# Modulated sequence network with attention, gated convolution, state-space and feed-forward layers

A Trainium2 kernel in Tile, and a series of changes to it. Each change is traced through the code, then its result is given.

The kernel takes 512 tokens of width 1024 through `block1`, `feed_forward`, `even` and `odd`, which hold attention, pooling, convolution, state-space and gated layers. Large products run in split form: `wtile` and `split` turn an fp32 matrix into a high part and a remainder, and `mm3` adds three TensorE matmuls into one PSUM bank. ScalarE and VectorE evacuate the banks and do the elementwise work, and GPSIMD takes a few SBUF-only elementwise operations and splits. Python generators yield amounts of work, and `run`, `fill`, `weave` and the `Background` queue interleave independent chains when the program is built. Tiles come from tagged pools whose slot counts stand in tables such as `SB_A`; recorded reads and writes order the engines, and a slot passes to the next tile of its tag when all accesses to the old one are done.

## The inputs

The reference program's inputs, by name, type and shape:

~~~text
x: float32 [1, 512, 1024]
c: float32 [1, 1024]
w_ada: float32 [1, 1024, 6144]
b_ada: float32 [1, 6144]
g_mix_pre: float32 [1, 1024]
g_mix_post: float32 [1, 1024]
g_ff_pre: float32 [1, 1024]
g_ff_post: float32 [1, 1024]
w_in: float32 [1, 1024, 5640]
b_f: float32 [1, 8]
w_pool: float32 [1, 4, 64, 64]
pool_scale: float32 [1, 256]
conv_w: float32 [1, 3, 256]
w_branch: float32 [1, 1024, 1024]
w_out: float32 [1, 1024, 1024]
w_ff1: float32 [1, 1024, 4096]
w_ff2: float32 [1, 4096, 1024]
positions_2: int32 [1, 512]
a_norm_w_2: float32 [1, 1024]
a_w_in_2: float32 [1, 1024, 6160]
a_conv_w_2: float32 [1, 4, 2048]
a_conv_b_2: float32 [1, 2048]
a_dt_bias_2: float32 [1, 16]
a_a_log_2: float32 [1, 16]
a_d_skip_2: float32 [1, 16]
a_ssd_norm_w_2: float32 [1, 1024]
a_dw_w_2: float32 [1, 31, 1024]
a_dw_b_2: float32 [1, 1024]
a_ln_w_2: float32 [1, 1024]
a_ln_b_2: float32 [1, 1024]
a_w_out_2: float32 [1, 2048, 1024]
c_norm_w_2: float32 [1, 1024]
c_w_in_2: float32 [1, 1024, 4096]
c_q_norm_w_2: float32 [1, 64]
c_k_norm_w_2: float32 [1, 64]
c_lq1_2: float32 [1, 64]
c_lk1_2: float32 [1, 64]
c_lq2_2: float32 [1, 64]
c_lk2_2: float32 [1, 64]
c_subln_w_2: float32 [1, 128]
c_w_out_2: float32 [1, 1024, 1024]
~~~

## The kernel

This version passes the check below. Parts that the changes do not touch are left out, as marked.

~~~python
import math
from contextlib import ExitStack
from itertools import chain
import numpy as np
import concourse.bass as bass
import concourse.tile as tile
from concourse import mybir
F32 = mybir.dt.float32
F32R = mybir.dt.float32r
BF16 = mybir.dt.bfloat16
AF = mybir.ActivationFunctionType
ALU = mybir.AluOpType
AX = mybir.AxisListType
P = 128
S = 512
D = 1024
NT = S // P
KB = D // P
NEG = -1e30
RMS_EPS = 1e-6
_COLS = [
    ("c", 8), ("b_ada", 48), ("g_mix_pre", 8), ("g_mix_post", 8), ("g_ff_pre", 8), ("g_ff_post", 8),
# ... lines 23 to 25 left out
_ROWS = [("b_f", 8), ("a_dt_bias", 16), ("a_a_log", 16), ("a_d_skip", 16), ("c_q16", 16), ("c_k16", 16),
         ("c_lq1", 64), ("c_lk1", 64), ("c_lq2", 64), ("c_lk2", 64), ("inv", 8)]
LAM_INIT = 0.8 - 0.6 * math.exp(-0.3 * 1)
# ... lines 29 to 31 left out
_OFF = {}
# ... lines 33 to 35 left out
    _n += _w
NCOLS = _n
BACC = dict(dynamic_dma_scratch_size=1024)
MARKS = []
PS_A = {"g": 2, "s": 3, "p": 2, "o": 1}
PS_E = {"g": 2, "p": 2, "o": 2, "c": 2}
SB_A = {"t4": 4, "t2": 6, "ta": 9, "aa": 2}
SB_FF = {"t4": 4, "t2": 14, "aa": 1}
SB_E = {"t4": 3, "tc": 7, "ta": 5, "tk": 4, "u": 3, "tl": 3}
SB_O = {"t4": 2, "t2": 6, "ta": 12, "tk": 2}
NW = 3
LNAT = 5
POOLJ = ()
WANT = 5.4
TCKW = dict(schedule_with_timeline_sim=True)
class Background:
    def __init__(self):
        self.jobs, self.credit, self.rate = [], 0.0, 0.0
    def add(self, job):
        self.jobs.append(job)
    def keep(self, n):
        while len(self.jobs) > n:
            self.step()
    def step(self):
        if next(self.jobs[0], None) is None:
            self.jobs.pop(0)
    def pump(self, c):
        self.credit += c * self.rate
# ... lines 64 to 67 left out
BG = Background()
def run(gen):
    for c in gen:
        BG.pump(c)
def fill(gen, want):
    got = 0.0
    while got < want:
# ... lines 75 to 78 left out
        BG.pump(c)
def weave(main, filler):
    for want in main:
        fill(filler, want)
class Net:
    def __init__(self, ctx, tc, a):
        self.tc, self.nc, self.a = tc, tc.nc, a
        nc = self.nc
        pool = lambda name, **kw: ctx.enter_context(tc.tile_pool(name=name, bufs=1, **kw))
# ... lines 88 to 96 left out
    def mark(self, label):
        ins = self.nc.cur_bb.bb.instructions
        MARKS.append((int(ins[-1].name.split("-")[1]) + 1, label))
    def phase(self, psum, sbuf):
# ... lines 101 to 104 left out
        self.ps = en(self.tc.tile_pool(name="ps", bufs=1, space=bass.MemoryType.PSUM, reuse_waits="tile"))
        self.tp = en(self.tc.tile_pool(name="tp", bufs=1, reuse_waits="tile"))
        self.psn, self.sbn = psum, sbuf
    def low(self, n=4000):
        return self.tc.high_priority(offset=-n)
    def bank(self, tag="g"):
        return self.ps.tile([P, 512], F32, tag=tag, name=f"ps_{tag}", bufs=self.psn[tag])
    def a8(self, shape, dt=F32, name="a8"):
        return self.ap.tile(shape, dt, tag="a8", name=name, bufs=12)
    def t4(self, shape, dt=F32, name="t4"):
        return self.tp.tile(shape, dt, tag="t4", name=name, bufs=self.sbn["t4"])
    def t2(self, shape, dt=F32, name="t2", tag="t2"):
        return self.tp.tile(shape, dt, tag=tag, name=name, bufs=self.sbn[tag])
    def small(self, n, name, bufs=3):
        return self.sm.tile([P, n], F32, tag=name, name=name, bufs=bufs)
    def col(self, name, i=0, n=1):
        o, w = _OFF[name]
        assert i + n <= w
        return self.cols[:, o + i:o + i + n]
    def setup(self):
        nc, cp = self.nc, self.cp
        self.cols = cp.tile([P, NCOLS], F32, name="cols")
        nc.sync.dma_start(out=self.cols, in_=self.a["cols"])
        kc = cp.tile([P, 2 * P], F32, name="kc")
# ... lines 129 to 131 left out
        self.ones = cp.tile([P, P], F32, name="ones")
        nc.vector.memset(self.ones, 1.0)
        self.neghalf = cp.tile([P, 1], F32, name="neghalf")
        nc.vector.memset(self.neghalf, -0.5)
        self.masks = self.t2([P, 2 * P], name="masks")
        self.ident_bf = cp.tile([P, P], BF16, name="ident_bf")
        self.trineg_bf = cp.tile([P, P], BF16, name="trineg_bf")
        self.segneg_bf = cp.tile([P, P], BF16, name="segneg_bf")
# ... lines 140 to 145 left out
    def wtile(self, src, nk, ncol, extra=False, pool=False):
        nc = self.nc
        raw = self.wp.tile([P, nk, ncol], F32, tag="raw", name="raw", bufs=2)
        nc.sync.dma_start(out=raw, in_=src.rearrange("(k p) c -> p k c", p=P))
        if extra:
            hi, lo = (self.a8([P, nk, ncol], F32R, name=n) for n in ("whi_x", "wlo_x"))
        else:
            hi = self.wp.tile([P, nk, ncol], F32R, tag="whi", name="whi", bufs=NW)
            lo = self.wp.tile([P, nk, ncol], F32R, tag="wlo", name="wlo", bufs=NW)
        step = max(1, 1024 // ncol)
        for k0 in range(0, nk, step):
            sl = slice(k0, min(nk, k0 + step))
            self.split(raw[:, sl], hi[:, sl], lo[:, sl], pool)
        return hi, lo
    def split(self, full, hi, lo, pool=False):
        nc = self.nc
        nc.scalar.activation(out=hi, in_=full, func=AF.Copy)
        (nc.gpsimd if pool else nc.vector).tensor_tensor(out=lo, in0=full, in1=hi.bitcast(F32), op=ALU.subtract)
    def split_scaled(self, x, hi, lo, scale, bias=None):
        nc = self.nc
        if bias is None:
            nc.scalar.activation(out=hi, in_=x, func=AF.Copy, scale=scale)
            nc.vector.scalar_tensor_tensor(out=lo, in0=x, scalar=scale, in1=hi.bitcast(F32), op0=ALU.mult, op1=ALU.subtract)
            return
        nc.scalar.activation(out=hi, in_=x, func=AF.Identity, scale=scale, bias=bias)
        full = self.t2(list(x.shape), name="full")
        nc.vector.tensor_scalar(out=full, in0=x, scalar1=scale, scalar2=bias, op0=ALU.mult, op1=ALU.add)
        nc.vector.tensor_tensor(out=lo, in0=full, in1=hi.bitcast(F32), op=ALU.subtract)
    def mm3(self, out, lh, ll, rh, rl, first, last):
        nc = self.nc
        nc.tensor.matmul(out, lh, rh, start=first, stop=False)
        nc.tensor.matmul(out, lh, rl, start=False, stop=False)
        nc.tensor.matmul(out, ll, rh, start=False, stop=last)
    def gemm_f(self, out, w, c0, act, kbs, t0=0, t1=S, first=True, last=True):
        for n, kb in enumerate(kbs):
            hi, lo = act[0][kb // 4], act[1][kb // 4]
            self.mm3(out, w[0][:, n, c0:c0 + P], w[1][:, n, c0:c0 + P],
                     hi[:, kb % 4, t0:t1], lo[:, kb % 4, t0:t1],
                     first and n == 0, last and n == len(kbs) - 1)
            yield 0.65 * (t1 - t0) / S
    def gemm_t(self, out, ws, act, t, kbs, first=True, last=True):
        for n, kb in enumerate(kbs):
            hi, lo = act[0][kb // 4], act[1][kb // 4]
            wh, wl = ws[n // 4]
            self.mm3(out, hi[:, kb % 4, t * P:(t + 1) * P], lo[:, kb % 4, t * P:(t + 1) * P],
                     wh[:, n % 4], wl[:, n % 4], first and n == 0, last and n == len(kbs) - 1)
            yield 0.65
    def wt2(self, w, c0, base=0, extra=False, pool=False):
        return [self.wtile(w[base + i * 512:base + (i + 1) * 512, c0:c0 + 512], 4, 512, extra and i == 1, pool) for i in range(2)]
    def act_tiles(self, nk=8, name="h"):
        return ([self.a8([P, 4, S], F32R, name=f"{name}_hi") for _ in range(nk // 4)],
                [self.a8([P, 4, S], F32R, name=f"{name}_lo") for _ in range(nk // 4)])
    def rstd(self, ssq, n, eps=RMS_EPS, w=1):
        nc = self.nc
        ms = self.small(w, f"ms{w}")
        nc.vector.tensor_scalar(out=ms, in0=ssq, scalar1=1.0 / n, scalar2=eps, op0=ALU.mult, op1=ALU.add)
        r = self.small(w, f"rs{w}")
        nc.gpsimd.tensor_tensor(out=r, in0=ms, in1=self.neghalf.to_broadcast([P, w]), op=ALU.pow)
        return r
# ... lines 205 to 239 left out
    def ada_raw(self, j, half, wide=False):
        raw = self.a8([P, 4, 512], name="raw_a") if wide else self.wp.tile([P, 4, 512], F32, tag="raw", name="raw", bufs=2)
        self.nc.sync.dma_start(out=raw, in_=self.a["w_ada"][half * 512:(half + 1) * 512, j * 512:(j + 1) * 512]
                               .rearrange("(k p) c -> p k c", p=P))
        return raw
# ... lines 245 to 256 left out
    def ada_mod(self, j, pm):
        self.nc.vector.tensor_tensor(out=self.mod[:, 4 * j:4 * j + 4], in0=pm[:, 0:4], in1=self.col("b_ada", 4 * j, 4), op=ALU.add)
# ... lines 259 to 264 left out
    def pre_scale(self, which, g, i=0, n=8):
        s = self.cp.tile([P, n], F32, name=f"sc_{g}_{i}")
        self.nc.vector.scalar_tensor_tensor(out=s, in0=self.mod[:, 8 * which + i:8 * which + i + n], scalar=1.0,
                                            in1=self.col(g, i, n), op0=ALU.add, op1=ALU.mult)
        return s
    def gate_diag(self, which, g):
        nc = self.nc
        s = self.cp.tile([P, 8], F32, name=f"gt_{g}")
# ... lines 273 to 277 left out
    def gate_row(self, dg):
        nc = self.nc
        G = self.t4([P, D], name="G")
# ... lines 281 to 302 left out
    def block1(self):
# ... lines 304 to 315 left out
        self.csilu = self.cp.tile([P, 8], F32, name="csilu")
        nc.scalar.activation(out=self.csilu, in_=self.col("c", 0, 8), func=AF.Silu)
        self.mod = self.cp.tile([P, 48], F32, name="mod")
# ... lines 319 to 342 left out
        def modulate(hf):
            S_m = self.pre_scale(1, "g_mix_pre", hf * 4, 4)
            for f in range(4):
                self.split_scaled(xT[hf][:, f, :], h[0][hf][:, f, :], h[1][hf][:, f, :], S_m[:, f:f + 1],
                                  self.mod[:, hf * 4 + f:hf * 4 + f + 1])
# ... lines 348 to 411 left out
        sel = self.sm.tile([40, 8], F32R, name="sel")
        s32 = self.sm.tile([40, 8], F32, name="s32")
# ... lines 414 to 476 left out
    def gate_units(self, h, sg, jp=0):
        nc, a = self.nc, self.a
        for b in range(3):
            base = 2568 + b * 1024 + jp * 256
            w = self.wtile(a["w_in"][:, base:base + 256], 8, 256)
            if jp == 0 and b == 0:
                st = self.a8([P, 4, S], name="gate_a")
            for c in range(2):
                p = self.bank()
                yield from self.gemm_f(p, w, c * P, h, range(8))
                s = st[:, b * 2 + c, :] if jp == 0 and b < 2 else self.t2([P, S], name="gate", tag="ta" if jp else "t2")
                nc.scalar.activation(out=s, in_=p, func=AF.Tanh, scale=0.5)
                sg.append(s)
    def attention(self, q, k, v, cum, rows, sel, br):
        nc = self.nc
        its = [(j, e, i) for j in range(4) for e in range(2) for i in range(NT)]
        st = {}
        ncb, po, rinv, osb = {}, {}, {}, {}
        def bias(h):
            pn = self.bank("p")
            nc.tensor.matmul(pn, sel[:, h:h + 1].to_broadcast([40, P]), rows[0:40, :], start=True, stop=True)
            ncb[h] = self.t2([P, S], name="ncb", tag="ta")
            nc.scalar.activation(out=ncb[h], in_=pn, func=AF.Copy)
        def scores(n):
            j, e, i = its[n]
            h, nk, hp = 2 * j + e, (i + 1) * P, slice(e * 64, e * 64 + 64)
            if e == 0 and i == 0:
                rinv[j] = self.small(8, "rinv", 2)
            sc = self.bank("s")
            nc.tensor.matmul(sc[:, :nk], q[hp, j, i * P:nk], k[hp, j, :nk], start=True, stop=False)
            nc.tensor.matmul(sc[:, i * P:nk], self.ident_bf, self.trineg_bf, start=False, stop=True)
            lg = self.t2([P, S], name="lg", tag="ta")
            nc.vector.scalar_tensor_tensor(out=lg[:, :nk], in0=sc[:, :nk], scalar=cum[:, i * 8 + h:i * 8 + h + 1],
                                           in1=ncb[h][:, :nk], op0=ALU.add, op1=ALU.add)
            nm = self.small(1, "nm")
            nc.vector.tensor_reduce(out=nm, in_=lg[:, :nk], axis=AX.X, op=ALU.max, negate=True)
            sm = self.small(1, "sum")
            nc.scalar.activation(out=lg[:, :nk], in_=lg[:, :nk], func=AF.Exp, bias=nm, accum_out=sm)
            nc.vector.reciprocal(out=rinv[j][:, 2 * i + e:2 * i + e + 1], in_=sm)
            st[n] = lg
        def transp(n):
            j, e, i = its[n]
            nk = (i + 1) * P
            lg = st[n]
            pt = self.bank("p")
            for b in range(i + 1):
                nc.tensor.transpose(pt[:, b * P:(b + 1) * P], lg[:, b * P:(b + 1) * P], self.ident)
            pT = self.t2([P, S], name="pT", tag="ta")
            nc.scalar.activation(out=pT[:, :nk], in_=pt[:, :nk], func=AF.Copy)
            st[n] = pT
        def values(n):
# ... lines 528 to 532 left out
            for b in range(i + 1):
                nc.tensor.matmul(po[j][:, oc:oc + 64], pT[:, b * P:(b + 1) * P], v[:, b, h * 64:(h + 1) * 64],
                                 start=(b == 0), stop=(b == i))
            if e == 1 and i == NT - 1:
                o = self.t2([P, 8, 64], name="o", tag="ta")
                nc.vector.tensor_tensor(out=o, in0=po.pop(j).rearrange("p (a d) -> p a d", a=8),
                                        in1=rinv.pop(j).unsqueeze(2).to_broadcast([P, 8, 64]), op=ALU.mult)
                osb[j] = o
        def finish(j):
            o = osb.pop(j)
            pt = self.bank("p")
            for i in range(NT):
                nc.tensor.transpose(pt[:, i * P:(i + 1) * P], o[:, 2 * i:2 * i + 2, :].rearrange("p a d -> p (a d)"), self.ident)
            self.split(pt, br[0][0][:, j, :], br[1][0][:, j, :])
        N = len(its)
        bias(0)
        yield 1.0
        for m in range(N + 5):
            if m < N:
                scores(m)
                if its[m][2] == 2 and m // 4 + 1 < 8:
                    bias(m // 4 + 1)
            yield 0.65
            if 0 <= m - 2 < N:
                transp(m - 2)
            if 0 <= m - 3 < N:
                values(m - 3)
            if m - 5 >= 0 and (m - 5) % 8 == 7:
                finish((m - 5) // 8)
            yield 0.65
    def pool_mixer(self, h, br, outs):
        nc, a = self.nc, self.a
        wp = self.t2([P, 2, P], name="wpool")
# ... lines 566 to 572 left out
        for b in range(2):
# ... lines 574 to 579 left out
            for sh, p0, p1 in rngs:
                nx = self.t2([P, S], name="pw")
                if p0:
                    nc.vector.tensor_copy(out=nx[0:p0], in_=cur[0:p0])
                nc.vector.tensor_copy(out=nx[p0:p1, 0:sh], in_=cur[p0:p1, 0:sh])
                nc.vector.tensor_tensor(out=nx[p0:p1, sh:], in0=cur[p0:p1, sh:], in1=cur[p0:p1, :S - sh], op=ALU.add)
                cur = nx
            m = self.t2([P, S], name="pm")
            nc.vector.tensor_tensor(out=m, in0=cur, in1=inv[:, b, :], op=ALU.mult)
            nc.vector.tensor_tensor(out=m, in0=m, in1=u, op=ALU.subtract)
            outs.append((b, wp, m, br))
    def pool_out(self, outs):
        nc = self.nc
        for b, wp, m, br in outs:
            yield 0.9
            py = self.bank("p")
            nc.tensor.matmul(py, wp[:, b, :], m, start=True, stop=True)
            self.split_scaled(py, br[0][1][:, b, :], br[1][1][:, b, :], self.col("pool_scale", b))
    def short_conv(self, h, br):
        nc, a = self.nc, self.a
        ws = [self.wtile(a["w_in"][:, c0:c0 + 256], 8, 256) for c0 in (1800, 2056, 2312)]
        for b in range(2):
            z = []
            for w in ws:
                p = self.bank()
                yield from self.gemm_f(p, w, b * P, h, range(8))
                zz = self.t2([P, S], name="cz")
                nc.scalar.activation(out=zz, in_=p, func=AF.Copy)
                z.append(zz)
            ch, cb, u = z
            nc.vector.tensor_tensor(out=u, in0=u, in1=ch, op=ALU.mult)
            y = ch
            cw = lambda kk: self.col("conv_w", kk * 2 + b)
            nc.vector.tensor_scalar(out=y, in0=u, scalar1=cw(2), scalar2=None, op0=ALU.mult)
            for kk in (1, 0):
                sh = 2 - kk
                nc.vector.scalar_tensor_tensor(out=y[:, sh:], in0=u[:, :S - sh], scalar=cw(kk), in1=y[:, sh:], op0=ALU.mult, op1=ALU.add)
            nc.vector.tensor_tensor(out=y, in0=y, in1=cb, op=ALU.mult)
            self.split(y, br[0][1][:, 2 + b, :], br[1][1][:, 2 + b, :])
    def feed_forward(self, x1, h2, post):
        nc, a = self.nc, self.a
        NG = 8
        hid = {}
        self.mark("ff")
        def relu2(p, hi, lo):
            r = self.t2([P, S], name="relu")
            nc.scalar.activation(out=r, in_=p, func=AF.Relu)
            nc.vector.tensor_tensor(out=r, in0=r, in1=r, op=ALU.mult)
            self.split(r, hi, lo)
# ... lines 629 to 649 left out
        xd = self.dp.tile([S, D], F32, name="x2d")
# ... lines 651 to 654 left out
        def ff2(g):
            ws = [[self.wtile(a["w_ff2"][g * 512:(g + 1) * 512, n * 512:(n + 1) * 512], 4, 512)] for n in range(2)]
            act = hid.pop(g)
            for t in range(NT):
                for n in range(2):
                    p = self.bank("s" if t % 2 else "g")
                    run(self.gemm_t(p, ws[n], act, t, range(4)))
                    y = y2[t // 2][:, t % 2, n * 512:(n + 1) * 512]
                    if g == 0:
                        nc.scalar.activation(out=y, in_=p, func=AF.Copy)
                    else:
                        nc.vector.tensor_tensor(out=y, in0=p, in1=y, op=ALU.add)
                    if g == NG - 1 and t >= 2 and n == 0:
                        anorm(t - 2)
                if g == NG - 1:
                    xo = x1[t // 2][:, t % 2, :]
                    yt = y2[t // 2][:, t % 2, :]
                    self.post_norm([yt[:, 0:512], yt[:, 512:1024]], G_f, xo, xo)
                    xr.append(self.norm_pre(xo))
                    nc.sync.dma_start(out=xd[t * P:(t + 1) * P, :], in_=xo)
        ff1(0)
        for g in range(NG):
            if g == 2:
                self.ada_chunk(10)
# ... lines 679 to 688 left out
            ff2(g)
        return xd, ha, anorm
    def even(self, xd, ha, anorm):
        nc, a = self.nc, self.a
        w = a["a_w_in"]
        all8 = range(8)
        zs = {}
        def z_chunk(zc, after=()):
            wz = self.wt2(w, zc * 512, extra=zc == 0, pool=zc == 0)
            z = self.a8([P, NT, 512], name="zs")
            zs[zc] = z
            for t in range(NT):
                p = self.bank()
                yield from self.gemm_t(p, wz, ha, t, all8)
                nc.scalar.activation(out=z[:, t, :], in_=p, func=AF.Silu)
                if t < len(after):
                    after[t]()
        self.mark("z0dt")
        run(z_chunk(0, [lambda: anorm(2), lambda: anorm(3)]))
        self.phase(PS_E, SB_E)
        pd = self.bank("c")
# ... lines 710 to 716 left out
        hwd = self.col("a_dw_w", 0, 248)
        nc.vector.tensor_scalar(out=hwd, in0=hwd, scalar1=0.5, scalar2=None, op0=ALU.mult)
        cv = [self.a8([P, 4, S], name="cv") for _ in range(2)]
        cvb = lambda j: cv[j // 4][:, j % 4, :]
        ya = self.act_tiles(name="ya")
        ssum = self.t2([P, S], name="lnsum", tag="tl")
        def glu(j):
            wt = self.wtile2([w[:, 4112 + j * P:4112 + (j + 1) * P], w[:, 3088 + j * P:3088 + (j + 1) * P]])
            pg, pv = self.bank(), self.bank()
            yield from self.gemm_f(pg, wt, 0, ha, all8)
            th = self.t2([P, S], name="th", tag="tc")
            nc.scalar.activation(out=th, in_=pg, func=AF.Tanh, scale=0.5)
            yield from self.gemm_f(pv, wt, P, ha, all8)
            if j in POOLJ:
                ux = self.a8([P, 4, S], name="ux")
                u = ux[:, 0, :]
            else:
                BG.keep(2)
                u = self.t2([P, S], name="u", tag="u")
            nc.vector.scalar_tensor_tensor(out=u, in0=th, scalar=1.0, in1=pv, op0=ALU.add, op1=ALU.mult)
            if j in POOLJ:
                run(pool_conv(j, ux))
            else:
                BG.add(long_conv(j, u))
        done = []
        def conv_done(j):
            done.append(j)
            if len(done) > 1:
                nc.gpsimd.tensor_tensor(out=ssum, in0=cvb(done[0]) if len(done) == 2 else ssum, in1=cvb(j), op=ALU.add)
        def pool_conv(j, ux):
            u = ux[:, 0, :]
            o = cvb(j)
            tap = lambda k: hwd[:, k * 8 + j:k * 8 + j + 1]
            nc.scalar.activation(out=o, in_=u, func=AF.Identity, scale=tap(30), bias=self.col("a_dw_b", j))
            for k in range(29, -1, -1):
                sh = 30 - k
                v = ux[:, 1 + k % 3, :]
                nc.scalar.activation(out=v[:, :S - sh], in_=u[:, :S - sh], func=AF.Copy, scale=tap(k))
                nc.gpsimd.tensor_tensor(out=o[:, sh:], in0=v[:, :S - sh], in1=o[:, sh:], op=ALU.add)
                yield 0
            conv_done(j)
        def long_conv(j, u):
            o = self.bank("c")
            tap = lambda k: hwd[:, k * 8 + j:k * 8 + j + 1]
            nc.scalar.activation(out=o, in_=u, func=AF.Identity, scale=tap(30), bias=self.col("a_dw_b", j))
            for k in range(29, -1, -1):
                sh = 30 - k
                nc.vector.scalar_tensor_tensor(out=o[:, sh:], in0=u[:, :S - sh], scalar=tap(k), in1=o[:, sh:], op0=ALU.mult, op1=ALU.add)
                yield 1
            nc.scalar.activation(out=cvb(j), in_=o, func=AF.Copy)
            conv_done(j)
        def conv_units(g, outs):
            wx = self.wtile(w[:, 1024 + g * 256:1024 + (g + 1) * 256], 8, 256)
            wbc = self.wtile2([w[:, 2048 + g * P:2048 + (g + 1) * P], w[:, 2560 + g * P:2560 + (g + 1) * P]])
            for wt, c, ci in ((wx, 0, 2 * g), (wx, 1, 2 * g + 1), (wbc, 0, 8 + g), (wbc, 1, 12 + g)):
                p = self.bank()
                yield from self.gemm_f(p, wt, c * P, ha, all8)
                src = self.t2([P, S], name="xbc_in", tag="tc")
                nc.scalar.activation(out=src, in_=p, func=AF.Copy)
                o = self.t2([P, S], name="xbc", tag="tc")
                tap = lambda k: self.col("a_conv_w", k * 16 + ci)
                nc.scalar.activation(out=o, in_=p, func=AF.Identity, scale=tap(3), bias=self.col("a_conv_b", ci))
                for k in (2, 1, 0):
                    sh = 3 - k
                    nc.vector.scalar_tensor_tensor(out=o[:, sh:], in0=src[:, :S - sh], scalar=tap(k), in1=o[:, sh:], op0=ALU.mult, op1=ALU.add)
                nc.scalar.activation(out=o, in_=o, func=AF.Silu)
                outs.append(o)
        def dt_chain():
            pt = self.bank("p")
            for t in range(NT):
                nc.tensor.transpose(pt[:, t * 16:(t + 1) * 16], dF[:, t * P:(t + 1) * P], self.ident[0:16, 0:16])
            dt = sm("dt")
            nc.vector.tensor_tensor(out=v3(dt), in0=v3(pt[:, 0:64]), in1=bc(self.col("a_dt_bias", 0, 16)), op=ALU.add)
            l1 = self.log1p_exp(dt, 64, "tc")
            nc.vector.scalar_tensor_tensor(out=dt, in0=dt, scalar=0.0, in1=l1, op0=ALU.max, op1=ALU.add)
            am = self.small(16, "am", 1)
            nc.scalar.activation(out=am, in_=self.col("a_a_log", 0, 16), func=AF.Exp)
            da = sm("da")
            nc.vector.scalar_tensor_tensor(out=v3(da), in0=v3(dt), scalar=-1.0, in1=bc(am), op0=ALU.mult, op1=ALU.mult)
            yield 15.0
            pc = self.bank("p")
            for t in range(NT):
                sl = slice(t * 16, (t + 1) * 16)
                nc.tensor.matmul(pc[:, sl], self.tri, da[:, sl], start=True, stop=True)
                nc.tensor.matmul(pc[:, 64 + t * 16:80 + t * 16], self.ones, da[:, sl], start=True, stop=True)
            cs, ncs, ecs, dte, etot = sm("cs"), sm("ncs"), sm("ecs"), sm("dte"), sm("etot")
            nc.vector.tensor_copy(out=cs, in_=pc[:, 0:64])
            nc.vector.tensor_scalar(out=ncs, in0=cs, scalar1=-1.0, scalar2=None, op0=ALU.mult)
            nc.vector.tensor_tensor(out=dte, in0=pc[:, 64:128], in1=cs, op=ALU.subtract)
            nc.scalar.activation(out=dte, in_=dte, func=AF.Exp)
            nc.vector.tensor_tensor(out=dte, in0=dte, in1=dt, op=ALU.mult)
            nc.scalar.activation(out=etot, in_=pc[:, 64:128], func=AF.Exp)
            nc.scalar.activation(out=ecs, in_=cs, func=AF.Exp)
            yield 5.0
            pr = self.bank("p")
            for t in range(NT):
                nc.tensor.transpose(pr[0:16, t * P:(t + 1) * P], cs[:, t * 16:(t + 1) * 16], self.ident)
            full = self.t2([16, S], name="csrow_f", tag="tc")
            nc.scalar.activation(out=full, in_=pr[0:16, :], func=AF.Copy)
            nc.gpsimd.memset(rows.bitcast(F32), 0.0)
            nc.scalar.activation(out=rows[0:16], in_=full, func=AF.Copy)
            lo16 = self.t2([16, S], name="csrow_l", tag="tc")
            nc.vector.tensor_tensor(out=lo16, in0=full, in1=rows[0:16].bitcast(F32), op=ALU.subtract)
            nc.scalar.activation(out=rows[32:48], in_=lo16, func=AF.Copy)
        rows = self.t2([48, S], F32R, name="csrow", tag="tl")
        sel = self.sm.tile([48, 16], F32R, name="sel16")
        s32 = self.sm.tile([48, 16], F32, name="s3216")
        nc.sync.dma_start(out=s32, in_=a["sel16"])
        nc.gpsimd.tensor_copy(out=sel, in_=s32)
        def ssd_steps(g, outs, want):
# ... lines 827 to 855 left out
            def decay(e):
                h = 4 * g + e
                pe = self.bank("p")
                nc.tensor.matmul(pe, sel[:, h:h + 1].to_broadcast([48, P]), rows[0:48, :], start=True, stop=False)
                nc.tensor.matmul(pe, self.ident_bf, self.segneg_bf.unsqueeze(1).to_broadcast([P, NT, P]), start=False, stop=True)
                E = self.t2([P, S], name="E", tag="ta")
                for c in range(NT):
                    nc.scalar.activation(out=E[:, c * P:(c + 1) * P], in_=pe[:, c * P:(c + 1) * P], func=AF.Exp,
                                         bias=ncs[:, c * 16 + h:c * 16 + h + 1])
                nc.gpsimd.tensor_tensor(out=E, in0=E, in1=cb, op=ALU.mult)
                Es[e] = E
            def diag(e):
                E = Es.pop(e)
# ... lines 869 to 874 left out
            def state(c):
# ... lines 876 to 879 left out
                if prev is None:
                    nc.scalar.activation(out=nx, in_=pst[:, 0:256], func=AF.Copy)
                else:
                    nc.vector.tensor_tensor(out=r4(nx), in0=r4(prev), in1=hc(etot, c), op=ALU.mult)
                    nc.vector.tensor_tensor(out=nx, in0=nx, in1=pst[:, 0:256], op=ALU.add)
                prev = nx
            def off(c):
                po = self.bank("p")
                nc.tensor.matmul(po[:, 0:256], cF[:, c * P:(c + 1) * P], prev, start=True, stop=True)
                tmp = self.t2([P, 256], name="yo", tag="tk")
                nc.vector.tensor_tensor(out=r4(tmp), in0=r4(po[:, 0:256]), in1=hc(ecs, c), op=ALU.mult)
                nc.vector.tensor_tensor(out=xT[:, c, :], in0=xT[:, c, :], in1=tmp, op=ALU.add)
            decay(0)
            yield want
            if turns:
                turns.pop()()
            pds = [self.bank("o") for _ in range(2)]
            decay(1)
            yield want
            diag(0)
            decay(2)
            yield want
            diag(1)
            decay(3)
            state(0)
            yield want
            diag(2)
            off(1)
# ... lines 908 to 914 left out
            state(2)
            yield want
            off(3)
            nc.vector.tensor_tensor(out=xT, in0=xT, in1=zs[g // 2][:, :, (g % 2) * 256:(g % 2) * 256 + 256], op=ALU.mult)
            ssq = self.small(4, "ssq4")
            junk = self.t2([P, NT, 256], BF16, name="junk", tag="ta")
            for c in range(NT):
                nc.scalar.activation(out=junk[:, c, :], in_=xT[:, c, :], func=AF.Square, accum_out=ssq[:, c:c + 1])
            r = self.rstd(ssq, 256, w=4)
            for c in range(NT):
                nc.vector.tensor_scalar(out=xT[:, c, :], in0=xT[:, c, :], scalar1=r[:, c:c + 1], scalar2=None, op0=ALU.mult)
            def turn():
                for b in range(2):
                    pt = self.bank("p")
                    for c in range(NT):
                        nc.tensor.transpose(pt[:, c * P:(c + 1) * P], xT[:, c, b * P:(b + 1) * P], self.ident)
                    kb = 2 * g + b
                    self.split_scaled(pt, ya[0][kb // 4][:, kb % 4, :], ya[1][kb // 4][:, kb % 4, :], self.col("a_ssd_norm_w", kb))
            turns.append(turn)
            yield want
            if g == 3:
                yield 1.5 * want
                turns.pop()()
        turns = []
        yb = []
        zbs = {}
        def zb_units(jp):
            wz = self.wtile(w[:, 5136 + jp * 256:5136 + (jp + 1) * 256], 8, 256)
            for c in range(2):
                j = jp * 2 + c
                p = self.bank()
                yield from self.gemm_f(p, wz, c * P, ha, all8)
                zz = self.t2([P, S], name="zb", tag="tc" if j < 5 else "u")
                nc.scalar.activation(out=zz, in_=p, func=AF.Silu)
                zbs[j] = zz
        def gated(j):
            zz = zbs.pop(j)
            nc.vector.tensor_tensor(out=zz, in0=zz, in1=cvb(j), op=ALU.mult)
            self.split(zz, yb[0][j // 4][:, j % 4, :], yb[1][j // 4][:, j % 4, :])
# ... lines 954 to 956 left out
        def out_pre():
            ws = self.wt2(wo, 0)
            for t in range(2):
                pre[t] = self.bank()
                yield from self.gemm_t(pre[t], ws, ya, t, range(6), last=False)
            pre["w"] = ws
        cmean = self.cp.tile([P, P], F32, name="cmean")
        nc.vector.memset(cmean, 1.0 / D)
        def ln_steps():
            pm = self.bank("c")
            nc.tensor.matmul(pm, cmean, ssum, start=True, stop=True)
            sqs = self.t2([P, S], name="lnsq", tag="ta")
            for j in range(8):
                nc.vector.tensor_tensor(out=cvb(j), in0=cvb(j), in1=pm, op=ALU.subtract)
                sq = sqs if j == 0 else self.t2([P, S], name="sq", tag="ta")
                nc.scalar.activation(out=sq, in_=cvb(j), func=AF.Square)
                if j:
                    nc.gpsimd.tensor_tensor(out=sqs, in0=sqs, in1=sq, op=ALU.add)
            yield 3 * 5.2
            pv = self.bank("p")
            for t in range(NT):
                nc.tensor.matmul(pv[:, t:t + 1], sqs[:, t * P:(t + 1) * P], cmean[:, 0:1], start=True, stop=True)
            r = self.rstd(pv[:, 0:4], 1, eps=1e-5, w=4)
            dg = self.t2([P, NT, P], name="dgr", tag="ta")
            nc.vector.tensor_tensor(out=dg, in0=self.ident.unsqueeze(1).to_broadcast([P, NT, P]),
                                    in1=r.unsqueeze(2).to_broadcast([P, NT, P]), op=ALU.mult)
            yield 5.2
            pb = self.bank("c")
            for t in range(NT):
                nc.tensor.matmul(pb[:, t * P:(t + 1) * P], self.ones, dg[:, t, :], start=True, stop=True)
            rb = self.t2([P, S], name="rb", tag="ta")
            nc.scalar.activation(out=rb, in_=pb, func=AF.Copy)
            yb.extend(self.act_tiles(name="yb"))
            for j in range(8):
                nc.vector.tensor_tensor(out=cvb(j), in0=cvb(j), in1=rb, op=ALU.mult)
                nc.scalar.activation(out=cvb(j), in_=cvb(j), func=AF.Silu, scale=self.col("a_ln_w", j), bias=self.col("a_ln_b", j))
                gated(j)
        self.mark("glu/ssd")
        outs = [[] for _ in range(4)]
        BG.rate = 0.75
        base = chain(glu(0), conv_units(0, outs[0]), glu(1))
        fill(base, 2.0)
        weave(dt_chain(), base)
        run(base)
        base = chain(glu(2), conv_units(1, outs[1]), glu(3))
        weave(ssd_steps(0, outs[0], WANT), base)
        run(base)
        base = chain(glu(4), conv_units(2, outs[2]), glu(5))
        weave(ssd_steps(1, outs[1], WANT), base)
        run(base)
        base = chain(glu(6), z_chunk(1), conv_units(3, outs[3]), glu(7))
        weave(ssd_steps(2, outs[2], WANT * 1.4), base)
        run(base)
        base = chain(*(zb_units(jp) for jp in range(4)), out_pre())
        ln = ln_steps()
        def last_steps():
            for n, want in enumerate(ssd_steps(3, outs[3], 5.2)):
                if n == LNAT:
                    BG.keep(0)
                    next(ln)
                yield want
            yield "end"
            yield from ln
# ... lines 1020 to 1041 left out
        xd3 = self.dp.tile([S, D], F32, name="x3d")
# ... lines 1043 to 1058 left out
    def wtile2(self, srcs):
        nc = self.nc
        raw = self.wp.tile([P, 8, 256], F32, tag="raw", name="raw", bufs=2)
        for i, s in enumerate(srcs):
            nc.sync.dma_start(out=raw[:, :, i * P:(i + 1) * P], in_=s.rearrange("(k p) c -> p k c", p=P))
        hi = self.wp.tile([P, 8, 256], F32R, tag="whi", name="whi", bufs=NW)
        lo = self.wp.tile([P, 8, 256], F32R, tag="wlo", name="wlo", bufs=NW)
        for k0 in range(0, 8, 4):
            self.split(raw[:, k0:k0 + 4], hi[:, k0:k0 + 4], lo[:, k0:k0 + 4], pool=True)
        return hi, lo
    def odd_consts(self):
        nc, a = self.nc, self.a
        cp = self.cp
        pos = self.sm.tile([P, NT], mybir.dt.int32, name="pos")
# ... lines 1073 to 1094 left out
        for nm in ("q", "k"):
# ... lines 1096 to 1098 left out
            cf = cp.tile([P, 4, 32], F32, name=f"rot_{nm}")
# ... lines 1100 to 1117 left out
        self.qneg = cp.tile([1, P], BF16, name="qneg")
        nc.vector.memset(self.qneg, 0.0)
        nc.vector.memset(self.qneg[:, 0:64], NEG)
        self.one_bf = cp.tile([1, 64], BF16, name="one_bf")
        nc.vector.memset(self.one_bf, 1.0)
    def odd(self, xd, hc, cnorm):
# ... lines 1124 to 1127 left out
        QB, KB_, VB, GB = 0, 1024, 2048, 3072
        qkv = {}
        def qk_chunk(nm, base, hf, colscale):
# ... lines 1131 to 1133 left out
            cf = self.rot[nm]
            def turn(n, t):
                pt = self.bank("p")
                nf = n.rearrange("p m d -> p (m d)")
                for h in range(4):
                    nc.tensor.transpose(pt[:, h * P:(h + 1) * P], nf[:, h * P:(h + 1) * P], self.ident)
                nc.scalar.activation(out=dst[:, :, t * P:(t + 1) * P], in_=pt.rearrange("p (h q) -> p h q", h=4),
                                     func=AF.Copy, scale=colscale)
# ... lines 1142 to 1163 left out
        def flush(k=99):
            while self.late and k:
                f, x = self.late.pop(0)
                f(*x)
                k -= 1
        def plain_chunk(base, hf, func, name, after=None):
            ws = self.wt2(w, base + hf * 512)
            dst = self.a8([P, NT, 512], name=name)
            qkv[name, hf] = dst
            for t in range(NT):
                p = self.bank()
                yield from self.gemm_t(p, ws, hc, t, all8)
                nc.scalar.activation(out=dst[:, t, :], in_=p, func=func)
                if after and t == 0:
                    after()
                flush(1)
        def attn(hf, oh, want):
            q, k, v, gt = (qkv[n, hf] for n in ("q", "k", "v", "gt"))
            its = [(hl, i) for hl in range(4) for i in range(NT)]
            st, po, r1s, osb = {}, {}, {}, {}
            def scores(n):
                hl, i = its[n]
                nk = (i + 1) * P
                if i == 0:
                    r1s[hl] = self.small(4, "r1", 2)
                r1 = r1s[hl]
                e, s = [], []
                for m in range(2):
                    sc = self.bank("s")
                    mp = slice(m * 64, m * 64 + 64)
                    nc.tensor.matmul(sc[:, :nk], q[mp, hl, i * P:nk], k[mp, hl, :nk], start=True, stop=False)
                    nc.tensor.matmul(sc[:, i * P + 64:nk], self.qneg, self.one_bf, start=False, stop=True)
                    nm = self.small(1, "nm")
                    nc.vector.tensor_reduce(out=nm, in_=sc[:, :nk], axis=AX.X, op=ALU.max, negate=True)
                    et = self.t2([P, S], name="e", tag="ta")
                    sm = self.small(1, f"sum{m}")
                    nc.scalar.activation(out=et[:, :nk], in_=sc[:, :nk], func=AF.Exp, bias=nm, accum_out=sm)
                    e.append(et)
                    s.append(sm)
                nc.vector.reciprocal(out=r1[:, i:i + 1], in_=s[0])
                c = self.small(1, "cmix")
                nc.vector.reciprocal(out=c, in_=s[1])
                nc.vector.scalar_tensor_tensor(out=c, in0=c, scalar=s[0], in1=self.nlam, op0=ALU.mult, op1=ALU.mult)
                nc.vector.scalar_tensor_tensor(out=e[0][:, :nk], in0=e[1][:, :nk], scalar=c, in1=e[0][:, :nk], op0=ALU.mult, op1=ALU.add)
                st[n] = e[0]
            def transp(n):
                hl, i = its[n]
                nk = (i + 1) * P
                pt = self.bank("p")
                for b in range(i + 1):
                    nc.tensor.transpose(pt[:, b * P:(b + 1) * P], st[n][:, b * P:(b + 1) * P], self.ident)
                pT = self.t2([P, S], name="pT", tag="ta")
                nc.scalar.activation(out=pT[:, :nk], in_=pt[:, :nk], func=AF.Copy)
                st[n] = pT
            def values(n):
# ... lines 1219 to 1236 left out
                for i in range(NT):
                    nc.vector.scalar_tensor_tensor(out=o[:, i, :], in0=o[:, i, :], scalar=r[:, i:i + 1],
                                                   in1=gt[:, i, hl * P:(hl + 1) * P], op0=ALU.mult, op1=ALU.mult)
                osb[hl] = o
            def finish(hl):
                o = osb.pop(hl)
                pt = self.bank("p")
                for i in range(NT):
                    nc.tensor.transpose(pt[:, i * P:(i + 1) * P], o[:, i, :], self.ident)
                self.split_scaled(pt, oh[0][0][:, hl, :], oh[1][0][:, hl, :], self.subcol)
            N = len(its)
            for m in range(N + 5):
                if m < N:
                    scores(m)
                yield want
                if 0 <= m - 2 < N:
                    transp(m - 2)
                if 0 <= m - 3 < N:
                    values(m - 3)
                if m - 5 >= 0 and (m - 5) % 4 == 3:
                    finish((m - 5) // 4)
                yield want
        kcol = self.col("c_kn")
        self.mark("in0")
        run(plain_chunk(VB, 0, AF.Copy, "v", lambda: cnorm(3)))
        self.phase(PS_A, SB_O)
        run(qk_chunk("q", QB, 0, self.qcol))
        run(qk_chunk("k", KB_, 0, kcol))
# ... lines 1265 to 1319 left out
    def put(name, arr):
        o, w = _OFF[name]
        assert arr.shape == (P, w), (name, arr.shape, w)
        cols[:, o:o + w] = arr
# ... lines 1324 to 1360 left out
def kernel(**inputs):
# ... lines 1362 to 1365 left out
    for name, a in layout(inputs).items():
        a = np.ascontiguousarray(a)
        arrays[f"in_{name}"] = a
        args[name] = nc.dram_tensor(f"in_{name}", a.shape, mybir.dt.from_np(a.dtype), kind="ExternalInput").ap()
    args["out"] = nc.dram_tensor("out_0", (S, D), F32, kind="ExternalOutput").ap()
# ... lines 1371 to 1375 left out
~~~

## The check

Each version is built for the chip and then run in the instruction-level simulator with its race detector on. The run must end, and the outputs must be finite and agree with the reference within bounds. A version can fail by a data race (a PSUM bank conflict among them), a semaphore race, a deadlock, NaN or inf, wrong values, a read of memory that it has not written, or a refusal by the build. The simulator fills memory that was never written with NaN and refuses most reads of bytes that still belong to an earlier tile. Tile gives a tile its slot at its first write; tiles of one tag take their slots in the order in which the code first writes them, while other ready work may be reordered; a deadlock over slots is found when the kernel is built.

## Change 1, to the kernel above

This one passes the check and is taken as given; some later changes start from it.

~~~diff
--- before.py
+++ after.py
@@ -39,13 +39,16 @@
 MARKS = []
 PS_A = {"g": 2, "s": 3, "p": 2, "o": 1}
 PS_E = {"g": 2, "p": 2, "o": 2, "c": 2}
-SB_A = {"t4": 4, "t2": 6, "ta": 9, "aa": 2}
+SB_A = {"t4": 3, "t2": 6, "ta": 9, "qs": 2, "aa": 2}
 SB_FF = {"t4": 4, "t2": 14, "aa": 1}
 SB_E = {"t4": 3, "tc": 7, "ta": 5, "tk": 4, "u": 3, "tl": 3}
-SB_O = {"t4": 2, "t2": 6, "ta": 12, "tk": 2}
+SB_O = {"t4": 3, "t2": 6, "ta": 9, "qs": 3, "tk": 2}
 NW = 3
 LNAT = 5
 POOLJ = ()
+PX = (1, 2)
+PT = ()
+PZ = True
 WANT = 5.4
 TCKW = dict(schedule_with_timeline_sim=True)
 class Background:
@@ -171,6 +174,18 @@
         full = self.t2(list(x.shape), name="full")
         nc.vector.tensor_scalar(out=full, in0=x, scalar1=scale, scalar2=bias, op0=ALU.mult, op1=ALU.add)
         nc.vector.tensor_tensor(out=lo, in0=full, in1=hi.bitcast(F32), op=ALU.subtract)
+    def stack_heads(self, q, k, hp):
+        nc = self.nc
+        op = slice(64 - hp.start, 128 - hp.start)
+        qs = self.t2([P, S], F32R, name="qs", tag="qs")
+        ks = self.t4([P, 2, S], F32R, name="ks")
+        nc.scalar.activation(out=qs[hp], in_=q[hp], func=AF.Copy)
+        nc.vector.tensor_tensor(out=qs[op], in0=q[hp], in1=qs[hp].bitcast(F32), op=ALU.subtract)
+        nc.scalar.activation(out=ks[hp, 0], in_=k[hp], func=AF.Copy)
+        nc.scalar.activation(out=ks[op, 0], in_=k[hp], func=AF.Copy)
+        for half in (hp, op):
+            nc.vector.tensor_tensor(out=ks[half, 1], in0=k[hp], in1=ks[hp, 0].bitcast(F32), op=ALU.subtract)
+        return qs, ks
     def mm3(self, out, lh, ll, rh, rl, first, last):
         nc = self.nc
         nc.tensor.matmul(out, lh, rh, start=first, stop=False)
@@ -492,6 +507,10 @@
         its = [(j, e, i) for j in range(4) for e in range(2) for i in range(NT)]
         st = {}
         ncb, po, rinv, osb = {}, {}, {}, {}
+        heads = {}
+        def prep(h):
+            j, e = h // 2, h % 2
+            heads[h] = self.stack_heads(q[:, j, :], k[:, j, :], slice(e * 64, e * 64 + 64))
         def bias(h):
             pn = self.bank("p")
             nc.tensor.matmul(pn, sel[:, h:h + 1].to_broadcast([40, P]), rows[0:40, :], start=True, stop=True)
@@ -499,11 +518,13 @@
             nc.scalar.activation(out=ncb[h], in_=pn, func=AF.Copy)
         def scores(n):
             j, e, i = its[n]
-            h, nk, hp = 2 * j + e, (i + 1) * P, slice(e * 64, e * 64 + 64)
+            h, nk = 2 * j + e, (i + 1) * P
             if e == 0 and i == 0:
                 rinv[j] = self.small(8, "rinv", 2)
             sc = self.bank("s")
-            nc.tensor.matmul(sc[:, :nk], q[hp, j, i * P:nk], k[hp, j, :nk], start=True, stop=False)
+            qs, ks = heads[h]
+            for part in range(2):
+                nc.tensor.matmul(sc[:, :nk], qs[:, i * P:nk], ks[:, part, :nk], start=part == 0, stop=False)
             nc.tensor.matmul(sc[:, i * P:nk], self.ident_bf, self.trineg_bf, start=False, stop=True)
             lg = self.t2([P, S], name="lg", tag="ta")
             nc.vector.scalar_tensor_tensor(out=lg[:, :nk], in0=sc[:, :nk], scalar=cum[:, i * 8 + h:i * 8 + h + 1],
@@ -545,11 +566,14 @@
                 nc.tensor.transpose(pt[:, i * P:(i + 1) * P], o[:, 2 * i:2 * i + 2, :].rearrange("p a d -> p (a d)"), self.ident)
             self.split(pt, br[0][0][:, j, :], br[1][0][:, j, :])
         N = len(its)
+        prep(0)
         bias(0)
         yield 1.0
         for m in range(N + 5):
             if m < N:
                 scores(m)
+                if its[m][2] == 1 and m // 4 + 1 < 8:
+                    prep(m // 4 + 1)
                 if its[m][2] == 2 and m // 4 + 1 < 8:
                     bias(m // 4 + 1)
             yield 0.65
@@ -694,7 +718,7 @@
         all8 = range(8)
         zs = {}
         def z_chunk(zc, after=()):
-            wz = self.wt2(w, zc * 512, extra=zc == 0, pool=zc == 0)
+            wz = self.wt2(w, zc * 512, extra=zc == 0, pool=PZ)
             z = self.a8([P, NT, 512], name="zs")
             zs[zc] = z
             for t in range(NT):
@@ -766,7 +790,7 @@
             nc.scalar.activation(out=cvb(j), in_=o, func=AF.Copy)
             conv_done(j)
         def conv_units(g, outs):
-            wx = self.wtile(w[:, 1024 + g * 256:1024 + (g + 1) * 256], 8, 256)
+            wx = self.wtile(w[:, 1024 + g * 256:1024 + (g + 1) * 256], 8, 256, pool=g in PX)
             wbc = self.wtile2([w[:, 2048 + g * P:2048 + (g + 1) * P], w[:, 2560 + g * P:2560 + (g + 1) * P]])
             for wt, c, ci in ((wx, 0, 2 * g), (wx, 1, 2 * g + 1), (wbc, 0, 8 + g), (wbc, 1, 12 + g)):
                 p = self.bank()
@@ -778,6 +802,10 @@
                 nc.scalar.activation(out=o, in_=p, func=AF.Identity, scale=tap(3), bias=self.col("a_conv_b", ci))
                 for k in (2, 1, 0):
                     sh = 3 - k
+                    if k == 0 and g in PT:
+                        nc.scalar.activation(out=src, in_=src, func=AF.Copy, scale=tap(k))
+                        nc.gpsimd.tensor_tensor(out=o[:, sh:], in0=src[:, :S - sh], in1=o[:, sh:], op=ALU.add)
+                        continue
                     nc.vector.scalar_tensor_tensor(out=o[:, sh:], in0=src[:, :S - sh], scalar=tap(k), in1=o[:, sh:], op0=ALU.mult, op1=ALU.add)
                 nc.scalar.activation(out=o, in_=o, func=AF.Silu)
                 outs.append(o)
@@ -1243,7 +1271,9 @@
                 pt = self.bank("p")
                 for i in range(NT):
                     nc.tensor.transpose(pt[:, i * P:(i + 1) * P], o[:, i, :], self.ident)
-                self.split_scaled(pt, oh[0][0][:, hl, :], oh[1][0][:, hl, :], self.subcol)
+                full = self.t2([P, S], name="of")
+                nc.scalar.activation(out=full, in_=pt, func=AF.Copy, scale=self.subcol)
+                self.split(full, oh[0][0][:, hl, :], oh[1][0][:, hl, :])
             N = len(its)
             for m in range(N + 5):
                 if m < N:
~~~

## Change 2, on top of change 1

~~~diff
--- before.py
+++ after.py
@@ -919,8 +919,6 @@
                 nc.vector.tensor_tensor(out=xT[:, c, :], in0=xT[:, c, :], in1=tmp, op=ALU.add)
             decay(0)
             yield want
-            if turns:
-                turns.pop()()
             pds = [self.bank("o") for _ in range(2)]
             decay(1)
             yield want
@@ -951,19 +949,15 @@
             r = self.rstd(ssq, 256, w=4)
             for c in range(NT):
                 nc.vector.tensor_scalar(out=xT[:, c, :], in0=xT[:, c, :], scalar1=r[:, c:c + 1], scalar2=None, op0=ALU.mult)
-            def turn():
-                for b in range(2):
-                    pt = self.bank("p")
-                    for c in range(NT):
-                        nc.tensor.transpose(pt[:, c * P:(c + 1) * P], xT[:, c, b * P:(b + 1) * P], self.ident)
-                    kb = 2 * g + b
-                    self.split_scaled(pt, ya[0][kb // 4][:, kb % 4, :], ya[1][kb // 4][:, kb % 4, :], self.col("a_ssd_norm_w", kb))
-            turns.append(turn)
-            yield want
-            if g == 3:
-                yield 1.5 * want
-                turns.pop()()
-        turns = []
+            yield 2.5 * want
+            for b in range(2):
+                pt = self.bank("p")
+                for c in range(NT):
+                    nc.tensor.transpose(pt[:, c * P:(c + 1) * P], xT[:, c, b * P:(b + 1) * P], self.ident)
+                full = self.t2([P, S], name="yf", tag="ta")
+                kb = 2 * g + b
+                nc.scalar.activation(out=full, in_=pt, func=AF.Copy, scale=self.col("a_ssd_norm_w", kb))
+                self.split(full, ya[0][kb // 4][:, kb % 4, :], ya[1][kb // 4][:, kb % 4, :])
         yb = []
         zbs = {}
         def zb_units(jp):
@@ -1027,13 +1021,13 @@
         weave(dt_chain(), base)
         run(base)
         base = chain(glu(2), conv_units(1, outs[1]), glu(3))
-        weave(ssd_steps(0, outs[0], WANT), base)
+        weave(ssd_steps(0, outs[0], 4.2), base)
         run(base)
         base = chain(glu(4), conv_units(2, outs[2]), glu(5))
-        weave(ssd_steps(1, outs[1], WANT), base)
+        weave(ssd_steps(1, outs[1], 4.2), base)
         run(base)
         base = chain(glu(6), z_chunk(1), conv_units(3, outs[3]), glu(7))
-        weave(ssd_steps(2, outs[2], WANT * 1.4), base)
+        weave(ssd_steps(2, outs[2], 5.6), base)
         run(base)
         base = chain(*(zb_units(jp) for jp in range(4)), out_pre())
         ln = ln_steps()
@@ -1208,7 +1202,10 @@
         def attn(hf, oh, want):
             q, k, v, gt = (qkv[n, hf] for n in ("q", "k", "v", "gt"))
             its = [(hl, i) for hl in range(4) for i in range(NT)]
-            st, po, r1s, osb = {}, {}, {}, {}
+            st, po, r1s, osb, heads = {}, {}, {}, {}, {}
+            def prep(n):
+                hl, m = n // 2, n % 2
+                heads[hl, m] = self.stack_heads(q[:, hl, :], k[:, hl, :], slice(m * 64, m * 64 + 64))
             def scores(n):
                 hl, i = its[n]
                 nk = (i + 1) * P
@@ -1218,8 +1215,9 @@
                 e, s = [], []
                 for m in range(2):
                     sc = self.bank("s")
-                    mp = slice(m * 64, m * 64 + 64)
-                    nc.tensor.matmul(sc[:, :nk], q[mp, hl, i * P:nk], k[mp, hl, :nk], start=True, stop=False)
+                    qs, ks = heads[hl, m]
+                    for part in range(2):
+                        nc.tensor.matmul(sc[:, :nk], qs[:, i * P:nk], ks[:, part, :nk], start=part == 0, stop=False)
                     nc.tensor.matmul(sc[:, i * P + 64:nk], self.qneg, self.one_bf, start=False, stop=True)
                     nm = self.small(1, "nm")
                     nc.vector.tensor_reduce(out=nm, in_=sc[:, :nk], axis=AX.X, op=ALU.max, negate=True)
@@ -1271,13 +1269,15 @@
                 pt = self.bank("p")
                 for i in range(NT):
                     nc.tensor.transpose(pt[:, i * P:(i + 1) * P], o[:, i, :], self.ident)
-                full = self.t2([P, S], name="of")
-                nc.scalar.activation(out=full, in_=pt, func=AF.Copy, scale=self.subcol)
-                self.split(full, oh[0][0][:, hl, :], oh[1][0][:, hl, :])
+                self.split_scaled(pt, oh[0][0][:, hl, :], oh[1][0][:, hl, :], self.subcol)
             N = len(its)
+            prep(0)
+            prep(1)
             for m in range(N + 5):
                 if m < N:
                     scores(m)
+                    if m // 4 < 3 and m % 4 >= 2:
+                        prep(m // 4 * 2 + m % 4)
                 yield want
                 if 0 <= m - 2 < N:
                     transp(m - 2)
~~~

The change replaces the deferred `turn` closures of `ssd_steps` with inline transposes through a `yf` tile, adjusts the weave amounts, and makes `attn` use `stack_heads`. Two things are to be checked: whether five `ta` slots in `SB_E` serve `yf` beside the tiles of `ssd_steps` and `ln_steps`, and whether three `qs` and three `t4` slots suffice for the order of `prep` and `scores`.

`yf` is written by one activation and read only by the two instructions of `self.split`, which stand ahead of the next `yf`, so one is live at a time. `decay(2)` follows `diag(0)` and `decay(3)` follows `diag(1)`, so two `E` tiles are live. `junk` is complete before `yf` begins. In group 3, `next(ln)` adds `lnsq` and one `sq`; each `sq` is read by its add before the next one. The rest of `ln_steps`, with `dgr` and `rb`, starts only after `ssd_steps(3)` ends. At `next(ln)` the `E` of `decay(3)` and `bT` beside `lnsq` and `sq` fill four of five `ta` slots. The inline transposes also write `ya` blocks 0 to 5 in groups 0 to 2, before `out_pre` reads `range(6)`.

In `attn`, `prep(0)` and `prep(1)` build the first pair. After `scores(2)`, `prep(2)` adds a third tile of each kind, filling three `qs` and three `t4` slots; no printed line of `odd` takes another `t4` tile. `prep(3)` stands after `scores(3)`, the last reader of the first pair, so two slots are free by then. Steps 6, 7, 10 and 11 repeat these counts.

Verdict: it passes the check.

Result: the version passed the check.

## Change 3, on top of change 1

~~~diff
--- before.py
+++ after.py
@@ -718,7 +718,7 @@
         all8 = range(8)
         zs = {}
         def z_chunk(zc, after=()):
-            wz = self.wt2(w, zc * 512, extra=zc == 0, pool=PZ)
+            wz = self.wt2(w, zc * 512)
             z = self.a8([P, NT, 512], name="zs")
             zs[zc] = z
             for t in range(NT):
@@ -751,34 +751,10 @@
             th = self.t2([P, S], name="th", tag="tc")
             nc.scalar.activation(out=th, in_=pg, func=AF.Tanh, scale=0.5)
             yield from self.gemm_f(pv, wt, P, ha, all8)
-            if j in POOLJ:
-                ux = self.a8([P, 4, S], name="ux")
-                u = ux[:, 0, :]
-            else:
-                BG.keep(2)
-                u = self.t2([P, S], name="u", tag="u")
+            BG.keep(2)
+            u = self.t2([P, S], name="u", tag="u")
             nc.vector.scalar_tensor_tensor(out=u, in0=th, scalar=1.0, in1=pv, op0=ALU.add, op1=ALU.mult)
-            if j in POOLJ:
-                run(pool_conv(j, ux))
-            else:
-                BG.add(long_conv(j, u))
-        done = []
-        def conv_done(j):
-            done.append(j)
-            if len(done) > 1:
-                nc.gpsimd.tensor_tensor(out=ssum, in0=cvb(done[0]) if len(done) == 2 else ssum, in1=cvb(j), op=ALU.add)
-        def pool_conv(j, ux):
-            u = ux[:, 0, :]
-            o = cvb(j)
-            tap = lambda k: hwd[:, k * 8 + j:k * 8 + j + 1]
-            nc.scalar.activation(out=o, in_=u, func=AF.Identity, scale=tap(30), bias=self.col("a_dw_b", j))
-            for k in range(29, -1, -1):
-                sh = 30 - k
-                v = ux[:, 1 + k % 3, :]
-                nc.scalar.activation(out=v[:, :S - sh], in_=u[:, :S - sh], func=AF.Copy, scale=tap(k))
-                nc.gpsimd.tensor_tensor(out=o[:, sh:], in0=v[:, :S - sh], in1=o[:, sh:], op=ALU.add)
-                yield 0
-            conv_done(j)
+            BG.add(long_conv(j, u))
         def long_conv(j, u):
             o = self.bank("c")
             tap = lambda k: hwd[:, k * 8 + j:k * 8 + j + 1]
@@ -788,9 +764,10 @@
                 nc.vector.scalar_tensor_tensor(out=o[:, sh:], in0=u[:, :S - sh], scalar=tap(k), in1=o[:, sh:], op0=ALU.mult, op1=ALU.add)
                 yield 1
             nc.scalar.activation(out=cvb(j), in_=o, func=AF.Copy)
-            conv_done(j)
+            if j:
+                nc.gpsimd.tensor_tensor(out=ssum, in0=cvb(0) if j == 1 else ssum, in1=cvb(j), op=ALU.add)
         def conv_units(g, outs):
-            wx = self.wtile(w[:, 1024 + g * 256:1024 + (g + 1) * 256], 8, 256, pool=g in PX)
+            wx = self.wtile(w[:, 1024 + g * 256:1024 + (g + 1) * 256], 8, 256)
             wbc = self.wtile2([w[:, 2048 + g * P:2048 + (g + 1) * P], w[:, 2560 + g * P:2560 + (g + 1) * P]])
             for wt, c, ci in ((wx, 0, 2 * g), (wx, 1, 2 * g + 1), (wbc, 0, 8 + g), (wbc, 1, 12 + g)):
                 p = self.bank()
@@ -802,10 +779,6 @@
                 nc.scalar.activation(out=o, in_=p, func=AF.Identity, scale=tap(3), bias=self.col("a_conv_b", ci))
                 for k in (2, 1, 0):
                     sh = 3 - k
-                    if k == 0 and g in PT:
-                        nc.scalar.activation(out=src, in_=src, func=AF.Copy, scale=tap(k))
-                        nc.gpsimd.tensor_tensor(out=o[:, sh:], in0=src[:, :S - sh], in1=o[:, sh:], op=ALU.add)
-                        continue
                     nc.vector.scalar_tensor_tensor(out=o[:, sh:], in0=src[:, :S - sh], scalar=tap(k), in1=o[:, sh:], op0=ALU.mult, op1=ALU.add)
                 nc.scalar.activation(out=o, in_=o, func=AF.Silu)
                 outs.append(o)
@@ -1208,7 +1181,10 @@
         def attn(hf, oh, want):
             q, k, v, gt = (qkv[n, hf] for n in ("q", "k", "v", "gt"))
             its = [(hl, i) for hl in range(4) for i in range(NT)]
-            st, po, r1s, osb = {}, {}, {}, {}
+            st, po, r1s, osb, heads = {}, {}, {}, {}, {}
+            def prep(n):
+                hl, m = n // 2, n % 2
+                heads[hl, m] = self.stack_heads(q[:, hl, :], k[:, hl, :], slice(m * 64, m * 64 + 64))
             def scores(n):
                 hl, i = its[n]
                 nk = (i + 1) * P
@@ -1218,8 +1194,9 @@
                 e, s = [], []
                 for m in range(2):
                     sc = self.bank("s")
-                    mp = slice(m * 64, m * 64 + 64)
-                    nc.tensor.matmul(sc[:, :nk], q[mp, hl, i * P:nk], k[mp, hl, :nk], start=True, stop=False)
+                    qs, ks = heads[hl, m]
+                    for part in range(2):
+                        nc.tensor.matmul(sc[:, :nk], qs[:, i * P:nk], ks[:, part, :nk], start=part == 0, stop=False)
                     nc.tensor.matmul(sc[:, i * P + 64:nk], self.qneg, self.one_bf, start=False, stop=True)
                     nm = self.small(1, "nm")
                     nc.vector.tensor_reduce(out=nm, in_=sc[:, :nk], axis=AX.X, op=ALU.max, negate=True)
@@ -1271,13 +1248,15 @@
                 pt = self.bank("p")
                 for i in range(NT):
                     nc.tensor.transpose(pt[:, i * P:(i + 1) * P], o[:, i, :], self.ident)
-                full = self.t2([P, S], name="of")
-                nc.scalar.activation(out=full, in_=pt, func=AF.Copy, scale=self.subcol)
-                self.split(full, oh[0][0][:, hl, :], oh[1][0][:, hl, :])
+                self.split_scaled(pt, oh[0][0][:, hl, :], oh[1][0][:, hl, :], self.subcol)
             N = len(its)
+            prep(0)
+            prep(1)
             for m in range(N + 5):
                 if m < N:
                     scores(m)
+                    if m // 4 < 3 and m % 4 >= 2:
+                        prep(m // 4 * 2 + m % 4)
                 yield want
                 if 0 <= m - 2 < N:
                     transp(m - 2)
~~~

The change removes the `pool_conv` path and the Pool and extra-tile options of `z_chunk` and `conv_units` in `even`, sums `ssum` by index in `long_conv`, and makes `attn` use `stack_heads`. Two things are to be checked: whether `z_chunk(0)` can hold both weight pairs in the `NW` slots of `whi` and `wlo`, and whether each `prep` in `attn` finds `qs` and `t4` slots whose readers come earlier.

`self.wt2(w, zc * 512)` calls `wtile` twice with `extra` false, so `z_chunk(0)` takes two `whi` and two `wlo` tiles, and `NW = 3`. The last `ff2` weights are read by `run(self.gemm_t(p, ws[n], act, t, range(4)))`, written before `even` starts, so their slots come free without anything from `z_chunk`. In `wtile`, `raw` is read only by `split`. Both pairs fit with one slot over. The new `ssum` test is equally ordered: `BG.step` advances only `self.jobs[0]`, so the convolutions finish as 0, 1, 2 and on, and `cvb(0)` is written when `j == 1` reads it.

In `attn`, `prep(n)` builds head pair `n // 2`, half `n % 2`. Entering the loop, two `qs` and two `ks` are live. At m = 2, `prep(2)` takes the third slot of each tag; no printed line of `odd` takes another `t4` tile. At m = 3, `prep(3)` needs a fourth tile, but `scores(3)`, the last reader of pair 0, stands just before it and releases two. The same counts hold at m = 6, 7 and at 10, 11, and no `prep` follows for the last pair.

Verdict: it passes the check.

Result: the version passed the check.

## Change 4, to the kernel above

~~~diff
--- before.py
+++ after.py
@@ -594,7 +594,9 @@
             yield 0.9
             py = self.bank("p")
             nc.tensor.matmul(py, wp[:, b, :], m, start=True, stop=True)
-            self.split_scaled(py, br[0][1][:, b, :], br[1][1][:, b, :], self.col("pool_scale", b))
+            full = self.t2([P, S], name="pf")
+            nc.scalar.activation(out=full, in_=py, func=AF.Identity, scale=self.col("pool_scale", b))
+            self.split(full, br[0][1][:, b, :], br[1][1][:, b, :])
     def short_conv(self, h, br):
         nc, a = self.nc, self.a
         ws = [self.wtile(a["w_in"][:, c0:c0 + 256], 8, 256) for c0 in (1800, 2056, 2312)]
@@ -664,8 +666,6 @@
                         nc.scalar.activation(out=y, in_=p, func=AF.Copy)
                     else:
                         nc.vector.tensor_tensor(out=y, in0=p, in1=y, op=ALU.add)
-                    if g == NG - 1 and t >= 2 and n == 0:
-                        anorm(t - 2)
                 if g == NG - 1:
                     xo = x1[t // 2][:, t % 2, :]
                     yt = y2[t // 2][:, t % 2, :]
~~~

The change routes the scaled result of `pool_out` through an SBUF tile `pf` before `split`, and removes the `anorm(t - 2)` call from `ff2`. Two things are to be checked: whether `pf` gets a `t2` slot while `wpool` and the `pm` tiles in `outs` are held, and whether every token block of `ha` is written by `anorm` before `z_chunk(0)` reads it.

`pool_out` iterates over `outs`, which holds `wpool` and the two `pm` tiles. `pf` is written from `py` after the matmul has read `m`, and `split` reads it at once, ahead of the next `pf`. The three held tiles and one `pf` make four; the two `gate` tiles that `gate_units` can put in `t2` make six, and `SB_A` gives `"t2": 6`. Beside these, `pf` has its slot; the lines of `block1` that order `pool_out` against other `t2` users are left out.

The deleted line ran for `t` equal to 2 and 3, so `anorm(t - 2)` filled token blocks 0 and 1 of `ha`. The calls handed to `z_chunk(0)` are `anorm(2)` and `anorm(3)`, and they run as `after[t]()` behind the matmuls of `t = 0` and `t = 1`. At `t = 0`, `gemm_t` reads `hi[:, kb % 4, t * P:(t + 1) * P]`, columns 0 to 127 of the `ha` high tile, with the writer of that block gone.

`gemm_t` indexes `ha` as a pair from `act_tiles`, whose tiles share twelve `a8` slots, so those columns still belong to the slot's earlier tile. The simulator refuses that read.

Verdict: it reads memory that it has not written, or goes out of bounds.

Result: the version read memory that it had not written, or went out of bounds.

~~~text
RuntimeError: Attempt to read data for sbuf tensor ha_hi_3420 (id: 479) accessed memory that's potentially conflicting with
  - h2_hi_2939 (line 113, 
~~~
